# A change to a kernel

A Trainium2 kernel in raw Bass. Each change is traced through the code before it is run; then its result is given, and at the end why.

## The inputs

From the reference program:

~~~python
D_MODEL = 1024
BATCH = 1
SEQ = 512
DEPTH = 2
CHUNK = 64
N_META = 16
EPS = 1e-6
GLA_HEADS = 4
GLA_DV = D_MODEL // 2 // GLA_HEADS
GLA_DK = GLA_DV // 2
GLA_LOWRANK = 16
GLA_TAU = 16.0
FOX_DH = 64
FOX_HEADS = D_MODEL // 2 // FOX_DH
Q_BLOCK = 128
FORGET_BIAS_INIT = 4.0
D_FF = 128 * (-(-8 * D_MODEL // (3 * 128)))
CONV_W = 3
GLA_WIDTH = GLA_HEADS * GLA_DV
FOX_WIDTH = FOX_HEADS * FOX_DH
MIX_WIDTH = GLA_WIDTH + FOX_WIDTH
IN_SIZES = (GLA_HEADS * GLA_DK, GLA_HEADS * GLA_DK, GLA_WIDTH, GLA_WIDTH, GLA_LOWRANK,
            FOX_WIDTH, FOX_WIDTH, FOX_WIDTH, FOX_HEADS)
N_IN = sum(IN_SIZES)
DEPTH_2 = 1
N_HEADS = 8
HEAD_DIM = 128
ATTN_WIDTH = N_HEADS * HEAD_DIM
N_IDX_HEADS = 8
IDX_DIM = 64
TOPK_MAX = 256
CONV_WIDTH = D_MODEL
CONV_K = 3
D_FF_2 = ((8 * D_MODEL // 3 + 255) // 256) * 256
IDX_SCALE = (N_IDX_HEADS ** -0.5) * (IDX_DIM ** -0.5)
PROJ_WIDTH = int(sum(_PROJ_SIZES))
PROJ_SPLITS = [int(s) for s in np.cumsum(_PROJ_SIZES)[:-1]]
def setup_inputs(seed=0):
    out = dict(first_inputs(seed))
    for name, value in second_inputs(seed + 1).items():
        if name != "x":
            out[name + "_2"] = value
    return out
def setup_inputs(seed=0):
    import zlib
    import numpy as np
    out = dict(_drawn_inputs(seed))
    spreads = {}
    factors = {'gla_norm': 3.904, 'norm_mix_g_2': 2.725, 'norm_ffn_g_2': 11.273, 'norm_final_g_2': 8.027}
    for name, (base, spread) in spreads.items():
        noise = np.random.default_rng([zlib.crc32(name.encode()), seed]).standard_normal(out[name].shape)
        drawn = base * np.exp(spread * noise) if base else spread * noise
        out[name] = __import__('jax').numpy.asarray(drawn.astype(out[name].dtype))
    for name, factor in factors.items():
        out[name] = (out[name] * factor).astype(out[name].dtype)
    return out
~~~

## The kernel

This version passes the check below. Parts that the changes do not touch are left out, as marked.

~~~python
from collections import deque
from contextlib import ExitStack
from itertools import zip_longest
import numpy as np
import concourse.bass as bass
from concourse import mybir
F32 = mybir.dt.float32
F32R = mybir.dt.float32r
BF16 = mybir.dt.bfloat16
ALU = mybir.AluOpType
ACT = mybir.ActivationFunctionType
AX = mybir.AxisListType
D = 1024
L = 528
NM = 16
# ... lines 16 to 19 left out
TOK = [(0, 16), (16, 128), (144, 128), (272, 128), (400, 128)]
FULL = [(0, 0, 264), (1, 264, 264)]
REAL = [(0, 16, 512)]
TAPS = [(0, 12, 258), (1, 270, 258)]
HALVES = [(0, 272), (272, 256)]
# ... lines 25 to 27 left out
QSCALE = 128 ** -0.5
# ... lines 29 to 35 stand in the diff
    def fm(role, name, layer, c0, nk=8, k0=0, cols=128):
        out.append(((name, layer, k0, nk, [(c0, cols)]), role))
    def tm(role, name, layer, c0, cols):
        step = 1024 // cols
# ... lines 40 to 98 left out
    cols, at = [], 0
    def add(key, name, index, n):
        nonlocal at
        VEC[key] = at
        cols.append((name, index, n))
        at += -(-n // 128)
# ... lines 105 to 120 left out
PLAN = tiles()
ROLE = [role for _, role in PLAN]
SIZE = [nk * sum(n for _, n in cols) for (_, _, _, nk, cols), _ in PLAN]
WIDE = [sum(n for _, n in cols) for (_, _, _, _, cols), _ in PLAN]
# ... lines 125 to 134 left out
def schedule():
# ... lines 136 to 138 left out
    done = set()
    def step(*what):
        steps.append(what)
# ... lines 142 to 151 left out
        later = [("rest", i, q) for i in rests for q in range(REST_PARTS.get(ROLE[i][0], 1))]
# ... lines 153 to 201 left out
        nk = PLAN[i][0][3]
# ... lines 203 to 234 left out
        for _ in fg:
# ... lines 236 to 245 left out
        for _ in back:
            pass
        state["spread"] = False
    def attention(l):
# ... lines 250 to 277 left out
        def bg():
# ... lines 279 to 293 left out
                yield "blocked"
# ... lines 295 to 303 stand in the diff
            for v in range(4):
                step("go", l, v)
                yield
                yield
                step("gn", l, v)
# ... lines 309 to 312 left out
            while ("fq", l, 0) not in done:
# ... lines 314 to 345 stand in the diff
        def last():
            for _ in range(8):
                yield from fm()
        run(last())
    def ffn_conv(l):
        step("pads", l)
        def fg():
            for half in range(2):
                for jj in range(11):
                    first = half + jj == 0
# ... lines 356 to 456 left out
    def mix():
        for _ in range(16):
            yield from fm()
    run(mix())
    ffn_gate()
    step("rms", ("final",))
# ... lines 463 to 469 stand in the diff
    for s in STEPS:
# ... lines 471 to 481 left out
SPLIT_DONE = {}
# ... lines 483 to 509 left out
def first_of_stage(role):
# ... lines 511 to 520 stand in the diff
    return ap.rearrange("p a b -> p (a b)")
# ... lines 522 to 525 left out
class Tally:
    def __init__(self, sem):
        self.sem, self.n = sem, 0
    def one(self):
        self.n += 1
        return self.sem, 1
class Signals:
    def __init__(self, nc, ctx):
        def new(name):
            return ctx.enter_context(nc.semaphore(name))
# ... lines 536 to 548 stand in the diff
        self.rms_ln, self.act = new("rms_ln"), new("act")
        self.tm_act = new("tm_act")
# ... lines 551 to 558 stand in the diff
        self.d_hi, self.d_exp, self.d_pt, self.attn = new("d_hi"), new("d_exp"), new("d_pt"), new("attn")
        self.sig_a, self.m_hi = new("sig_a"), new("m_hi")
        self.w_lo, self.a_lo, self.sq_dve, self.dve = new("w_lo"), new("a_lo"), new("sq_dve"), new("dve")
        self.psum, self.tm_dve, self.rtok, self.mid = new("psum"), new("tm_dve"), new("rtok"), new("mid")
# ... lines 563 to 571 stand in the diff
        self.d_lo, self.d_max, self.d_last, self.d_norm = new("d_lo"), new("d_max"), new("d_last"), new("d_norm")
        self.mixed, self.m_lo, self.final = new("mixed"), new("m_lo"), new("final")
        self.consts, self.pool, self.sq_pool = new("consts"), new("pool"), new("sq_pool")
        self.kzero, self.idxzero, self.vzero = new("kzero"), new("idxzero"), new("vzero")
class Memory:
    def __init__(self, nc, ctx, nvec):
        def sb(name, shape, dt=F32, c=ctx):
            return c.enter_context(nc.sbuf_tensor(name, shape, dt))
# ... lines 580 to 589 left out
        self.ident = sb("ident", [128, 128])
        self.identb = sb("identb", [128, 128], BF16)
        self.trimask = sb("trimask", [128, 128])
        self.trib = sb("trib", [128, 128], BF16)
# ... lines 594 to 599 stand in the diff
        self.G = [ctx.enter_context(nc.psum_tensor(f"G{i}", [128, 2, 512], F32)) for i in range(2)]
        self.X = ctx.enter_context(nc.psum_tensor("X", [128, 4, 512], F32))
        with ExitStack() as c:
            self.mixT = sb("mixT", [128, 8, L], F32, c)
# ... lines 604 to 606 left out
            self.gk = sb("gk", [128, 5, 256], F32, c)
# ... lines 608 to 615 stand in the diff
            self.gate = self.S[:, :, :, :].rearrange("p a b c -> p (a b c)")[:, 0:4 * L].rearrange("p (a t) -> p a t", a=4)
            with ExitStack() as cg:
# ... lines 618 to 630 stand in the diff
            self.Hs = sb("Hs", [128, 2, L + 2], F32, c)
            self.Av = sb("Av", [128, 4, L], F32, c)
        with ExitStack() as c:
            self.masks = [sb(f"mask{i}", [128, 4 + TOK[i + 1][0] + 128], F32, c) for i in range(4)]
# ... lines 635 to 668 left out
    def vc(self, key, j=0, n=1):
        c = VEC[key] + j
        return self.vec[:, c:c + n]
# ... lines 672 to 674 left out
        parts, g = parts_of(ROLE[i]), self.G[BANK[i]]
# ... lines 676 to 682 left out
def pe_program(nc, m, s):
    e = nc.tensor
    X = m.X
# ... lines 686 to 718 left out
        nk, n = PLAN[i][0][3], len(SPLIT_DONE[i])
# ... lines 720 to 722 left out
        role, g, parts = ROLE[i], BANK[i], parts_of(ROLE[i])
        nk, k0, w = PLAN[i][0][3], PLAN[i][0][2], WIDE[i]
# ... lines 725 to 727 left out
        xh, xl, t0 = operand(role)
# ... lines 729 to 752 left out
        nk = 1024 // cols
# ... lines 754 to 773 left out
        t0 = TOK[j][0]
        for kk in range(nk):
# ... lines 776 to 803 left out
        for j, (t0, _) in enumerate(TOK):
            done = e.matmul(X[:, 2, 2 * j:2 * j + 1], m.rbc[:, t0:t0 + 128], m.ident[:, 0:1], start=True, stop=True)
        done.then_inc(s.rtok_mm, 1)
    BLOCKS = ((0,), (1, 2), (3, 4))
# ... lines 808 to 813 left out
        mt = TOK[BLOCKS[bk][0]][1]
# ... lines 815 to 821 left out
        mt = TOK[BLOCKS[bk][0]][1]
# ... lines 823 to 847 left out
    def go(l, v):
        pr, (lo, n) = v // 2, HALVES[v % 2]
# ... lines 850 to 853 left out
        for c in range(9):
            t0, nt = (0, 16) if c == 0 else (16 + 64 * (c - 1), 64)
            if lo <= t0 < lo + n:
                for hh in range(2):
# ... lines 858 to 860 left out
                    if t0 + nt == lo + n:
                        done.then_inc(s.go, 1)
    def gn(l, v):
        n = HALVES[v % 2][1]
        if v == 0:
            e.wait_ge(s.gdec_exp, l + 1)
            e.wait_ge(s.tm_act, 3 * TM_NTH["fv", l])
        else:
            e.wait_ge(s.gn_ln, 4 * l + v)
# ... lines 870 to 935 stand in the diff
        for i in range(4):
            t0 = TOK[i + 1][0]
            done = e.transpose(X[:, 2, 8 * i:8 * i + 8], m.tmpn[64:72, 1, t0:t0 + 128], m.ident[64:72, 64:72])
        done.then_inc(s.iw, 1)
    def iscore(i, h):
# ... lines 941 to 943 left out
        end = TOK[i + 1][0] + 128
# ... lines 945 to 950 left out
        parts = [(0, 0, end)] if end <= 512 else FULL
# ... lines 952 to 970 left out
        end, hb = TOK[i + 1][0] + 128, h % 2
# ... lines 972 to 977 left out
        parts = [(0, 0, end)] if end <= 512 else FULL
# ... lines 979 to 997 left out
# ... lines 998 to 1004 stand in the diff
            parts[kind](*args)
def act_program(nc, m, s, XT):
    e = nc.scalar
    X = m.X
    own = Tally(s.act)
    table = {"set": None}
    BLOCKS = ((0,), (1, 2), (3, 4))
# ... lines 1012 to 1023 left out
        e.activation(out, h, ACT.Copy, scale=g).then_inc(s.a_hi, 1)
# ... lines 1025 to 1037 left out
        t0 = NM if key == ("ffn2",) else 0
        operand_high(m.aH[:, j, t0:L], m.hT[:, j, t0:L], m.vc(key if len(key) == 2 else "ffn2", j))
    def sq(key, j):
        t0 = NM if key in (("ffn2",), ("final",)) else 0
# ... lines 1042 to 1052 left out
        t0 = NM if key in (("ffn2",), ("final",)) else 0
        ps, out = (X[:, 0, 0:512], m.rbc[:, t0:L]) if t0 else (X[:, 0:2, 0:264], halves(m.rbc[:, :]))
        e.wait_ge(s.rms_mm, RMS["rms", key])
        lnexp()
        e.activation(out, ps, ACT.Ln, scale=1.0 / D, bias=m.epsc[:, 0:1]).then_inc(*own.one())
        e.wait_ge(own.sem, own.n)
        e.activation(out, out, ACT.Exp, scale=-0.5).then_inc(s.rms, 1)
# ... lines 1060 to 1066 left out
        one, both = (m.tmpn[:, 0, NM:L], m.rbc) if j == 0 else (m.tmpn[:, 1, NM:L], m.tmpn[:, 2, :])
# ... lines 1068 to 1080 left out
        e.activation(r1, ln1, ACT.Exp, scale=-1.0).then_inc(s.rms_ln, 1)
# ... lines 1082 to 1085 left out
        e.activation(r1, ln1, ACT.Exp, scale=-0.5).then_inc(s.rms_ln, 1)
    def tmout(i, j):
# ... lines 1088 to 1097 left out
        ps = token_major_bank(m, i, j)[:, 0:WIDE[i]]
        out, r = token_major_out(m, role, j), m.rtok[:, j:j + 1]
        if j == 0 and role[0] in ("fv", "vv"):
            if role[0] == "vv":
                e.wait_ge(s.vzero, 1)
            else:
                e.wait_ge(s.kzero, role[1] + 1)
            out, ps, r = out[0:16], ps[0:16], r[0:16]
        e.activation(out, ps, ACT.Copy, scale=r).then_inc(s.tm_act, 1)
    def rest(i, q):
        role = ROLE[i]
# ... lines 1109 to 1125 stand in the diff
            g, sg = m.gate[:, h % 2, :], m.gate[:, 2 + h % 2, :]
            lnexp()
            if q == 0:
# ... lines 1129 to 1131 left out
                e.activation(sg, g, ACT.Exp, scale=-1.0).then_inc(*own.one())
# ... lines 1133 to 1138 left out
        elif role[0] == "up":
            _, l, half, jj, which = role
# ... lines 1141 to 1228 left out
        mt, w = TOK[js[0]][1], 256 * len(js)
# ... lines 1230 to 1234 left out
        e.activation(tv, tv, ACT.Exp, scale=-1.0).then_inc(*own.one())
        e.wait_ge(own.sem, own.n)
        e.activation(tv, tv, ACT.Ln, bias=m.ones[0:mt, 0:1]).then_inc(s.gz_ln, 1)
    def gb(l, bk):
        n = 3 * l + bk + 1
        js = BLOCKS[bk]
        mt, w = TOK[js[0]][1], 256 * len(js)
# ... lines 1242 to 1245 left out
    def gdec(l):
        e.wait_ge(s.gdec, l + 1)
        lnexp()
        e.activation(flat(m.dec[:, :, :]), X[:, 2, 0:16], ACT.Exp, scale=1.0 / 16).then_inc(s.gdec_exp, 1)
    def go(l, v):
        n = HALVES[v % 2][1]
        e.wait_ge(s.go, 8 * l + 2 * v + 2)
        if v:
            e.wait_ge(s.gn, 4 * l + v)
# ... lines 1255 to 1261 stand in the diff
        lnexp()
        e.activation(r, X[:, 2:4, 0:n], ACT.Ln, scale=1.0 / 128, bias=m.epsc[:, 0:1]).then_inc(s.gn_ln, 1)
        e.wait_ge(s.gn_ln, 4 * l + v + 1)
        e.activation(r, r, ACT.Exp, scale=-0.5).then_inc(s.gn_exp, 1)
    def fsum(l):
        e1 = m.mixT[0:8, 6, :]
        e.wait_ge(s.fsum, 3 * l + 1)
        lnexp()
        e.activation(e1, m.ffT[:, :], ACT.Abs).then_inc(*own.one())
        e.wait_ge(own.sem, own.n)
# ... lines 1272 to 1310 stand in the diff
        ps = X[:, 2 * b, 0:end] if end <= 512 else X[:, 2 * b:2 * b + 2, 0:264]
        out = m.rel[:, b, 0:end] if end <= 512 else halves(m.rel[:, b, :])
        e.wait_ge(s.iscore, n + 2 - n % 2)
        if n >= 2:
            e.wait_ge(s.scored, n - 1)
        e.activation(out, ps, ACT.Relu).then_inc(s.relu, 1)
    def dt(n):
        nt = min(n % 4 + 2, 4)
# ... lines 1319 to 1322 left out
    def ds(n):
        end = TOK[n % 4 + 1][0] + 128
        row, sc = m.Sb2[n % 2][:, 0:end], m.sm2[:, :, n % 8]
        e.wait_ge(s.d_max, n + 1)
        lnexp()
        e.activation(row, row, ACT.Exp, bias=sc[:, 0:1], scale=-1.0, accum_out=sc[:, 2:3]).then_inc(s.d_exp, 1)
    def do(n):
        h, i = divmod(n, 4)
        e.wait_ge(s.do, n + 1)
        e.activation(m.attnT[:, h, 128 * i:128 * i + 128], X[:, 3, 0:128], ACT.Copy).then_inc(s.attn, 1)
    for j in range(1, 8, 2):
# ... lines 1334 to 1340 stand in the diff
            parts[kind](*args)
# ... lines 1342 to 1349 left out
def dve_program(nc, m, s):
    e = nc.vector
    X = m.X
    own = Tally(s.dve)
    BLOCKS = ((0,), (1, 2), (3, 4))
# ... lines 1355 to 1367 left out
        t0 = NM if key == ("ffn2",) else 0
# ... lines 1369 to 1399 left out
        t0 = NM if key in (("ffn2",), ("final",)) else 0
# ... lines 1401 to 1423 left out
        ps = token_major_bank(m, i, j)[:, 0:WIDE[i]]
        e.tensor_scalar(token_major_out(m, role, j), ps, m.rtok[:, j:j + 1], None, ALU.mult).then_inc(s.tm_dve, 1)
    def scaled(i, out, rows=slice(0, 128), by=None):
        parts = parts_of(ROLE[i])
        lo, hi = parts[0][1], parts[-1][1] + parts[-1][2]
        rb, ps, out = split_view(m.rbc[rows, lo:hi], parts), m.psum(i, rows), split_view(out, parts)
# ... lines 1430 to 1432 left out
    def evac(i):
# ... lines 1434 to 1492 left out
        elif role[0] == "ya":
            d = m.sga[:, role[1], :]
            e.wait_ge(s.sig_a, role[1] + 1)
            e.tensor_tensor(d, d, m.psum(i), ALU.mult).then_inc(s.psum, 1)
# ... lines 1497 to 1502 left out
    def rest(i, q):
# ... lines 1504 to 1512 stand in the diff
            e.wait_ge(s.q_hi, 4 * l + p + 1)
            e.tensor_tensor(m.qL[:, p % 2, :], m.tmpn[:, 2, :], m.qH[:, p % 2, :].bitcast(F32),
                            ALU.subtract).then_inc(s.q_lo, 1)
        elif role[0] == "gr":
            l, h = role[1:]
            mx = m.mixT[:, h, :]
# ... lines 1519 to 1526 left out
        elif role[0] == "up":
            _, l, half, jj, which = role
# ... lines 1529 to 1619 left out
        mt, w = TOK[js[0]][1], 256 * len(js)
# ... lines 1621 to 1627 left out
        mt, w = TOK[js[0]][1], 256 * len(js)
# ... lines 1629 to 1657 left out
    def gn(l, v):
        lo, n = HALVES[v % 2]
# ... lines 1660 to 1663 left out
        for hh in range(2):
            h = 2 * (v // 2) + hh
            e.scalar_tensor_tensor(out=m.mixT[:, h, lo:lo + n], in0=X[:, hh, 0:n], scalar=m.vc(("gla", l), h),
                                   in1=m.Sb[:, hh, 0:n], op0=ALU.mult, op1=ALU.mult).then_inc(s.mix_gla, 1)
    def fsum(l):
        e1, e2 = m.mixT[0:8, 6, :], m.mixT[0:8, 7, :]
        e.wait_ge(s.psum, NTH["evac", AT["ffglr", l]])
        e.tensor_scalar(m.ffT[:, :], m.ffT[:, :], m.vec[0:8, VEC["bf", l]:VEC["bf", l] + 1], None,
                        ALU.add).then_inc(s.fsum, 1)
        e.wait_ge(s.fsum_ln, l + 1)
        e.scalar_tensor_tensor(out=e2, in0=m.ffT[:, :], scalar=0.0, in1=e1, op0=ALU.min,
# ... lines 1675 to 1731 stand in the diff
    def iscore(i, h):
        n, b = 8 * i + h, h % 2
        end = TOK[i + 1][0] + 128
        sc, w = m.masks[i][:, 4:4 + end], m.wtok[:, i, h:h + 1]
# ... lines 1736 to 1743 left out
    def itri(i):
        end = TOK[i + 1][0] + 128
# ... lines 1746 to 1748 left out
    def top(i, r):
        end, b = TOK[i + 1][0] + 128, r % 2
# ... lines 1751 to 1760 left out
        end = TOK[i + 1][0] + 128
# ... lines 1762 to 1771 left out
    def ds(n):
        i, b = n % 4, n % 2
        end = TOK[i + 1][0] + 128
        ps = X[:, 0, 0:end] if end <= 512 else X[:, 0:2, 0:264]
        sv = m.Sb2[b][:, 0:end] if end <= 512 else halves(m.Sb2[b])
        nv = m.masks[i][:, 4:4 + end] if end <= 512 else halves(m.masks[i][:, 4:4 + end])
# ... lines 1778 to 1782 left out
        e.tensor_tensor_reduce(sv, ps, nv, 1.0, 3e38, ALU.add, ALU.min, m.sm2[:, 0:1, n % 8]).then_inc(s.d_max, 1)
    def dn(n):
        end = TOK[n % 4 + 1][0] + 128
        row, sc = m.Sb2[n % 2][:, 0:end], m.sm2[:, :, n % 8]
        e.wait_ge(s.d_exp, n + 1)
        e.reciprocal(sc[:, 3:4], sc[:, 2:3]).then_inc(*own.one())
        e.wait_ge(own.sem, own.n)
# ... lines 1790 to 1797 stand in the diff
def pool_program(nc, m, s, CS):
    e = nc.gpsimd
    own = Tally(s.pool)
    before = [own.sem, 0]
# ... lines 1802 to 1804 left out
    def constant(t, first, base=None, value=None, op=None):
        ordered()
        e.memset(t, first).then_inc(*own.one())
        before[:] = [own.sem, own.n]
        if op is not None:
            ordered()
            e.affine_select(out=t, in_=t, compare_op=op, fill=value, base=base, pattern=[[-1, 128]],
                            channel_multiplier=1).then_inc(*own.one())
            before[:] = [own.sem, own.n]
    def sq(key, j):
        if not adds_on_pool(key, j):
            return
        t0 = NM if key in (("ffn2",), ("final",)) else 0
# ... lines 1818 to 1820 left out
        e.tensor_tensor(acc, acc, m.tmpn[:, 1 + j % 2, t0:L], ALU.add).then_inc(s.sq_pool, 1)
        before[:] = [s.sq_pool, n]
    def zeros(l):
# ... lines 1824 to 1838 stand in the diff
        e.wait_ge(s.fsum, 3 * l + 3)
# ... lines 1840 to 1851 stand in the diff
            constant(m.masks[i][:, 0:4], 1e38)
        ordered()
        e.memset(m.masks[3][:, 0:4], 1e38).then_inc(s.idxzero, 1)
# ... lines 1855 to 1865 left out
    constant(m.trib[:, :], 0.0, 0, BIG, ALU.is_ge)
    constant(m.after[:, :], 1.0, 0, 0.0, ALU.is_gt)
    constant(m.after[64:128, 0:64], 0.0)
    constant(m.ones[:, :], 1.0)
# ... lines 1870 to 1875 stand in the diff
    parts = {"sq": sq, "zeros": zeros, "fsum": fsum, "sums": sums, "idxpads": idxpads, "rtok": rtok}
# ... lines 1877 to 1879 left out
def sp_program(nc, m, s, W, XT, MT, VE, WAU, OUT):
    e = nc.sync
    offs, at = [], 0
# ... lines 1883 to 1895 left out
    def pads(l):
# ... lines 1897 to 1912 left out
    parts = {"split": split, "pads": pads, "store": store}
# ... lines 1914 to 1928 left out
    parts = []
    for name, layer, k0, nk, cols in chunk_plan():
# ... lines 1931 to 1933 left out
        at = 0
# ... lines 1935 to 1943 left out
    at = 0
# ... lines 1945 to 1970 left out
    sums = nc.dram_tensor("sums", (2, 8, L), F32, kind="Internal").ap()
# ... lines 1972 to 1974 left out
~~~

## The check

Each version is built for the chip and then run in the instruction-level simulator with its race detector on. The run must end, and the outputs must be finite and agree with the reference within bounds. A version can fail by a data race, a semaphore race, a deadlock, NaN or inf, wrong values, a read of memory that it has not written, or a refusal by the build. The simulator fills memory that was never written with NaN and refuses most reads of bytes that still belong to an earlier tile.

## Change 1, to the kernel above

~~~diff
--- before.py
+++ after.py
@@ -29,7 +29,7 @@
 IDX_SCALE = (8 ** -0.5) * (64 ** -0.5)
 TOPK = 132
 GATES = 3
-RATE_STATE, RATE_OUT, RATE_FOX, RATE_INDEX, RATE_HEADS = 0.5, 0.75, 1.2, 0.33, 0.62
+RATE_STATE, RATE_OUT, RATE_FOX, RATE_INDEX, RATE_HEADS = 0.5, 0.75, 0.8, 0.33, 0.62
 LNEXP = "natural_log_exp_and_others"
 def tiles():
     out = []
@@ -295,9 +295,8 @@
             for c in range(9):
                 step("gst", l, c)
                 yield
-            step("fzero", l)
-            step("sums", l, 0)
-            step("sums", l, 1)
+            for h in range(4):
+                step("sums", l, h)
             while ("fv", l) not in done:
                 yield "blocked"
             done.add("state")
@@ -314,32 +313,51 @@
                 yield "blocked"
             for _ in range(3):
                 yield
-            for s in range(45):
-                p, u = divmod(s, 10)
-                if s < 40:
+            for w in range(18):
+                p, i = w // 4, w % 4 + 1
+                if w < 16:
                     while ("fq", l, p) not in done:
                         yield "blocked"
-                    step("fs", l, p, u)
-                    if u in (4, 9) and p < 3:
-                        step("sums", l, 2 * p + 2 + u // 9)
-                    if u == 9:
+                    step("fs", l, w)
+                    if i == 1 and 1 <= p < 3:
+                        step("sums", l, 2 * p + 2)
+                        step("sums", l, 2 * p + 3)
+                    if i == 4:
                         done.add(("pair", p))
-                if s >= 13 and s % 10 == 3:
-                    step("fnorm", l, s // 10 - 1)
-                yield
-                if 2 <= s < 42:
-                    step("fo", l, *divmod(s - 2, 10))
-                if s >= 12 and s % 10 == 2:
-                    step("fss", l, s // 10 - 1)
-                yield
-                if 1 <= s < 41:
-                    step("ft", l, *divmod(s - 1, 10))
-                if s >= 11 and s % 10 == 1:
-                    step("fsq", l, s // 10 - 1)
-                if s >= 13 and s % 10 == 3:
-                    step("ftail", l, s // 10 - 1)
-                    done.add(("mix", 3 + s // 10))
-                yield
+                yield
+                if 1 <= w < 17:
+                    step("ft", l, w - 1, 0)
+                yield
+                if i == 3 and p:
+                    step("nsum", l, p - 1, 1)
+                    yield
+                if 2 <= w:
+                    step("fo", l, w - 2)
+                if w < 16:
+                    step("fn", l, w, 0)
+                yield
+                if i == 3 and p:
+                    step("ftail", l, p - 1)
+                    done.add(("mix", 3 + p))
+                if 1 <= w < 17:
+                    step("ft", l, w - 1, 1)
+                if w < 16:
+                    step("fn", l, w, 1)
+                    if i == 3:
+                        step("fmeta", l, w)
+                yield
+                if i == 1 and p:
+                    step("ft", l, w - 1, 2)
+                    yield
+                if i == 2 and p:
+                    step("nsq", l, p - 1)
+                    yield
+                    step("nsum", l, p - 1, 0)
+                    yield
+            step("nsum", l, 3, 1)
+            yield
+            step("ftail", l, 3)
+            done.add(("mix", 7))
         done.difference_update([x for x in done if x in ("state", "out") or x[0] in ("pair", "mix")])
         run(fg(), bg(), lambda: RATE_FOX if "out" in done else RATE_OUT if "state" in done else RATE_STATE)
         step("mixin", l, 7)
@@ -463,7 +481,7 @@
     for j in range(8):
         step("store", j)
     return steps
-REST_PARTS = {"fk": 2, "gr": 3, "cc": 2, "cb": 2}
+REST_PARTS = {"gr": 3, "cc": 2, "cb": 2}
 STEPS = schedule()
 def ordinals():
     n, out = {}, {}
@@ -511,10 +529,10 @@
     return (role[0] in ("ffglr", "ki") or (role[0] in ("part", "out") and role[2] == 0)
             or (role[0] == "up" and role[2:] == (0, 0, 0)) or (role[0] in ("down", "d2") and role[-1] == 0)
             or (role[0] in ("yc", "ya", "mo") and role[1] == 0) or role == ("u2", 0, 0))
-def fox_unit(l, p, u):
-    return (4 * l + p) * 10 + u
-def fox_last(l, p, u):
-    return 2 * (4 * l + p) + (u + 1) // 5
+def fox_round(l, w, r):
+    return 9 * (4 * l + w // 4) + 2 * (w % 4) + r
+def fox_rounds(w):
+    return 3 if w % 4 == 3 else 2
 def halves(ap):
     return ap.rearrange("p (a b) -> p a b", a=2)
 def flat(ap):
@@ -536,13 +554,13 @@
         self.ring = [new(f"ring{i}") for i in range(NR)]
         self.inputs, self.alpha, self.meta2, self.out = new("inputs"), new("alpha"), new("meta2"), new("out")
         self.x = [new(f"x{j}") for j in range(8)]
-        self.csum, self.negc = new("csum"), [new("negc0"), new("negc1")]
+        self.csum, self.negc = new("csum"), [new(f"negc{i}") for i in range(4)]
         self.chunk = new("chunk")
         self.rms_mm, self.rtok_mm = new("rms_mm"), new("rtok_mm")
         self.gz, self.gb, self.gdec, self.gst = new("gz"), new("gb"), new("gdec"), new("gst")
         self.go, self.gn, self.tm_mm = new("go"), new("gn"), new("tm_mm")
         self.ft, self.fs = new("ft"), new("fs")
-        self.fo, self.ftail = new("fo"), new("ftail")
+        self.fo, self.nsum = new("fo"), new("nsum")
         self.iw, self.iscore = new("iw"), new("iscore")
         self.dt, self.ds, self.do = new("dt"), new("ds"), new("do")
         self.w_hi, self.a_hi, self.square, self.rms = new("w_hi"), new("a_hi"), new("square"), new("rms")
@@ -551,8 +569,8 @@
         self.k_hi, self.q_hi = new("k_hi"), new("q_hi")
         self.gz_ln, self.gb_exp, self.gdec_exp = new("gz_ln"), new("gb_exp"), new("gdec_exp")
         self.sigm, self.go_sq, self.gn_ln, self.gn_exp = new("sigm"), new("go_sq"), new("gn_ln"), new("gn_exp")
-        self.f_exp, self.f_pt, self.fnorm_sq, self.fnorm_exp = new("f_exp"), new("f_pt"), new("fnorm_sq"), new("fnorm_exp")
-        self.mix_fox, self.fsum_ln = new("mix_fox"), new("fsum_ln")
+        self.f_exp, self.f_pt, self.f_out = new("f_exp"), new("f_pt"), new("f_out")
+        self.nsq, self.n_ln, self.n_exp, self.fsum_ln = new("nsq"), new("n_ln"), new("n_exp"), new("fsum_ln")
         self.conv0, self.gate, self.hid_hi = new("conv0"), new("gate"), new("hid_hi")
         self.mid_sq, self.qi_hi, self.ki_hi, self.relu = new("mid_sq"), new("qi_hi"), new("ki_hi"), new("relu")
         self.z_hi, self.sig_b, self.conv2 = new("z_hi"), new("sig_b"), new("conv2")
@@ -563,9 +581,8 @@
         self.mid_sum = new("mid_sum")
         self.k_lo, self.q_lo = new("k_lo"), new("q_lo")
         self.la, self.kd, self.state, self.mix_gla, self.gated_mix = new("la"), new("kd"), new("state"), new("mix_gla"), new("gated_mix")
-        self.fzero = new("fzero")
-        self.fsum, self.f_max, self.f_last, self.f_recip, self.f_out = new("fsum"), new("f_max"), new("f_last"), new("f_recip"), new("f_out")
-        self.fnorm, self.fnorm_sum = new("fnorm"), new("fnorm_sum")
+        self.fsum, self.f_max, self.f_norm, self.mix_fox = new("fsum"), new("f_max"), new("f_norm"), new("mix_fox")
+        self.f_meta = new("f_meta")
         self.taps, self.gated, self.hid_lo = new("taps"), new("gated"), new("hid_lo")
         self.qi_lo, self.ki_lo, self.wtok, self.scored = new("qi_lo"), new("ki_lo"), new("wtok"), new("scored")
         self.top, self.mask, self.prod, self.z_in, self.z_lo = new("top"), new("mask"), new("prod"), new("z_in"), new("z_lo")
@@ -594,6 +611,7 @@
         self.after = sb("after", [128, 128])
         self.ones = sb("ones", [128, 128])
         self.ind2 = sb("ind2", [128, 2])
+        self.both = sb("both", [128, 128])
         self.epsc = sb("epsc", [128, 1])
         self.tmpn = sb("tmpn", [128, 3, L])
         self.gains = sb("gains", [128, 8])
@@ -608,8 +626,8 @@
             self.fv = sb("fv", [128, 5, 512], F32, c)
             self.qH = sb("qH", [128, 2, L], F32R, c)
             self.qL = sb("qL", [128, 2, L], F32R, c)
-            self.kH = sb("kH", [128, 4, L], F32R, c)
-            self.kL = sb("kL", [128, 4, L], F32R, c)
+            self.kH = sb("kH", [128, 2, L], F32R, c)
+            self.kL = sb("kL", [128, 2, L], F32R, c)
             self.S = sb("S", [128, 9, 2, 128], F32, c)
             self.dec = sb("dec", [128, 2, 8], F32, c)
             self.gt = flat(self.gk[:, :, :])[:, 0:2 * L].rearrange("p (a t) -> p a t", a=2)
@@ -618,13 +636,11 @@
                 self.la = sb("la", [128, 5, 256], F32, cg)
                 self.gv = sb("gv", [128, 5, 512], F32, cg)
             with ExitStack() as cf:
-                self.negc = sb("negc", [128, 2, L], F32, cf)
-                self.Sb = sb("Sb", [128, 2, L], F32, cf)
-                self.PT = sb("PT", [128, 2, 5, 128], F32, cf)
-                self.ot = sb("ot", [128, 2, 5, 128], F32, cf)
-                self.osq = sb("osq", [128, 5, 128], F32, cf)
+                self.negc = sb("negc", [128, 4, L], F32, cf)
+                self.Sb = sb("Sb", [128, 4, L], F32, cf)
+                self.PT = sb("PT", [128, 4, 5, 128], F32, cf)
+                self.osq = sb("osq", [128, L], F32, cf)
                 self.sm = sb("sm", [128, 8, 8], F32, cf)
-                self.ss = sb("ss", [128, 10], F32, cf)
         with ExitStack() as c:
             self.hidH = sb("hidH", [128, 11, L], F32R, c)
             self.hidL = sb("hidL", [128, 11, L], F32R, c)
@@ -870,66 +886,78 @@
         e.wait_ge(s.go_sq, 4 * l + v + 1)
         e.matmul(X[:, 2, 0:n], m.ones[:, :], m.gt[:, 0, 0:n], start=True, stop=True)
         e.matmul(X[:, 3, 0:n], m.ones[:, :], m.gt[:, 1, 0:n], start=True, stop=True).then_inc(s.gn, 1)
-    def ft(l, p, u):
-        i, b, n = u % 5, u % 2, fox_unit(l, p, u)
-        e.wait_ge(s.f_exp, n + 1)
-        if (p, u) == (0, 0):
+    def fs(l, w):
+        p, i, n = w // 4, w % 4 + 1, 16 * l + w
+        t0 = TOK[i][0]
+        if i == 1:
+            e.wait_ge(s.k_lo, 4 * l + p + 1)
+            e.wait_ge(s.q_lo, 4 * l + p + 1)
+        if w == 0:
+            e.wait_ge(s.mix_gla, 8 * l + 8)
+        else:
+            e.wait_ge(s.f_max, 2 * n)
+        if i == 4:
+            e.wait_ge(s.f_meta, 2 * (4 * l + p) + 2)
+        pieces = [(t0, 0, t0 + 128, 0) if i < 4 else (t0, NM, 512, 0)]
+        if i == 1:
+            pieces.append((0, 0, NM, 144))
+        if i == 3:
+            pieces.append((TOK[4][0], 0, NM, 400))
+        for tq, lo, nk, at in pieces:
+            for c, (a, k) in enumerate(((m.qH, m.kH), (m.qH, m.kL), (m.qL, m.kH))):
+                for hh in range(2):
+                    r = slice(64 * hh, 64 * hh + 64)
+                    e.matmul(X[:, hh, at:at + nk], a[r, p % 2, tq:tq + 128], k[r, p % 2, lo:lo + nk], start=(c == at == 0),
+                             stop=(c == 2 and at == 400), skip_group_check=True)
+        diagonal = [(NM, 128)] * (i == 1) + [(144, NM) if i == 1 else (t0 if i < 4 else t0 - NM, 128)]
+        for at, mt in diagonal:
+            for hh in range(2):
+                done = e.matmul(X[:, hh, at:at + mt], m.identb[:, :], m.trib[:, 0:mt], start=False, stop=True,
+                                skip_group_check=True)
+                if (at, mt) == diagonal[-1]:
+                    done.then_inc(s.fs, 1)
+    def ft(l, w, r):
+        i, n, t = w % 4 + 1, 16 * l + w, fox_round(l, w, r)
+        if r < 2:
+            e.wait_ge(s.f_norm, 2 * n + r + 1)
+        if (w, r) == (0, 0):
             e.wait_ge(s.gn_ln, 4 * l + 4)
         else:
-            e.wait_ge(s.f_pt, n)
-        for j in range(i + 1):
-            o = X[:, 2, 128 * j:128 * j + 128] if j < 4 else X[:, 1, 0:128]
-            done = e.transpose(o, m.Sb[:, b, TOK[j][0]:TOK[j][0] + 128], m.ident[:, :])
+            e.wait_ge(s.f_pt, t)
+        if r < 2:
+            tiles = [(r, 144)] * (i == 1) + [(r, TOK[j][0]) for j in range(min(i + 1, 4))]
+        else:
+            tiles = [(hh, TOK[4][0]) for hh in range(2)]
+        for q, (hh, at) in enumerate(tiles):
+            done = e.transpose(X[:, 2, 128 * q:128 * q + 128], m.Sb[:, 2 * (n % 2) + hh, at:at + 128], m.ident[:, :])
         done.then_inc(s.ft, 1)
-    def fs(l, p, u):
-        hh, i = divmod(u, 5)
-        n, (t0, mt) = fox_unit(l, p, u), TOK[i]
-        end = t0 + mt
-        if i == 0:
-            e.wait_ge(s.k_lo, 2 * (4 * l + p) + hh + 1)
-        if u == 0:
-            e.wait_ge(s.q_lo, 4 * l + p + 1)
-        if (p, u) == (0, 0):
-            e.wait_ge(s.mix_gla, 8 * l + 8)
-        else:
-            e.wait_ge(s.f_max, n)
-        if i == 4 and fox_last(l, p, u) > 1:
-            e.wait_ge(s.f_last, fox_last(l, p, u) - 1)
-        if p and u == 4:
-            e.wait_ge(s.mix_fox, 4 * l + p)
-        parts = [(0, 0, end)] if end <= 512 else FULL
-        kk = 2 * (p % 2) + hh
-        for c, (a, k) in enumerate(((m.qH, m.kH), (m.qH, m.kL), (m.qL, m.kH))):
-            for bank, lo, nn in parts:
-                e.matmul(X[:, bank, 0:nn], a[:, p % 2, t0:t0 + 128], k[:, kk, lo:lo + nn], start=(c == 0), stop=False,
-                         skip_group_check=True)
-        dl = t0 - parts[-1][1]
-        e.matmul(X[:, parts[-1][0], dl:dl + mt], m.identb[:, :], m.trib[:, 0:mt], start=False, stop=True,
-                 skip_group_check=True).then_inc(s.fs, 1)
-    def fo(l, p, u):
-        hh, i = divmod(u, 5)
-        n, b = fox_unit(l, p, u), u % 2
-        c = slice(128 * p + 64 * hh, 128 * p + 64 * hh + 64)
-        if (p, u) == (0, 0):
+    def fo(l, w):
+        p, i, n = w // 4, w % 4 + 1, 16 * l + w
+        if w == 0:
             e.wait_ge(s.tm_act, 3 * TM_NTH["fv", l])
             e.wait_ge(s.tm_dve, 2 * TM_NTH["fv", l])
             e.wait_ge(s.gn_ln, 4 * l + 4)
         else:
             e.wait_ge(s.f_out, n)
-        e.wait_ge(s.f_pt, n + 1)
-        if i == 4:
-            e.wait_ge(s.f_last, fox_last(l, p, u))
-        for j in range(i + 1):
-            done = e.matmul(X[:, 3, 0:64], m.PT[:, b, j, :], m.fv[:, j, c], start=(j == 0), stop=(j == i))
-        done.then_inc(s.fo, 1)
-    def ftail(l, p):
-        e.wait_ge(s.fnorm, 4 * l + p + 1)
-        e.wait_ge(s.f_max, fox_unit(l, p + 1, 3) + 1 if p < 3 else fox_unit(l, 3, 9) + 1)
-        e.wait_ge(s.f_last, fox_last(l, p, 9))
-        for j, (t0, _) in enumerate(TOK):
-            o = X[:, 0, t0:t0 + 128] if t0 < 272 else X[:, 1, t0 - 272:t0 - 144]
-            done = e.transpose(o, m.osq[:, j, :], m.ident[:, :])
-        done.then_inc(s.ftail, 1)
+        if i == 1 and p:
+            e.wait_ge(s.n_ln, 2 * (4 * l + p))
+        e.wait_ge(s.f_pt, fox_round(l, w, fox_rounds(w) - 1) + 1)
+        at = NM if i == 1 else 0
+        tiles = [(0, 0, 0, NM, True, True)] * (i == 1)
+        tiles += [(j, j + (i == 1), at, 128, j == 0, j == i) for j in range(i + 1)]
+        for q, (j, t, at, nq, first, last) in enumerate(tiles):
+            for hh in range(2):
+                c = 128 * p + 64 * hh
+                done = e.matmul(X[64 * hh:64 * hh + 64, 3, at:at + nq], m.fv[:, j, c:c + 64],
+                                m.PT[:, 2 * (n % 2) + hh, t, 0:nq], start=first, stop=last)
+                if q == len(tiles) - 1:
+                    done.then_inc(s.fo, 1)
+    def nsum(l, p, q):
+        if q == 0:
+            e.wait_ge(s.nsq, 4 * l + p + 1)
+        else:
+            e.wait_ge(s.n_ln, 2 * (4 * l + p) + 1)
+        e.matmul(X[:, 3, 0:264], m.both[:, :], m.osq[:, 264 * q:264 * q + 264], start=True, stop=True).then_inc(s.nsum, 1)
     def iw():
         e.wait_ge(s.psum, NTH["evac", AT["ki",]])
         e.wait_ge(s.mid, 1)
@@ -998,7 +1026,7 @@
     e.wait_ge(s.inputs, 32)
     e.wait_ge(s.consts, 1)
     parts = {"mm": mm, "tm": tm, "rms": rms, "rmsmid": rmsmid, "rtok": rtok, "gz": gz, "gb": gb, "gdec": gdec, "gst": gst,
-             "go": go, "gn": gn, "ft": ft, "fs": fs, "fo": fo, "ftail": ftail, "iw": iw, "is": iscore, "dt": dt, "ds": ds,
+             "go": go, "gn": gn, "ft": ft, "fs": fs, "fo": fo, "nsum": nsum, "iw": iw, "is": iscore, "dt": dt, "ds": ds,
              "do": do}
     for kind, *args in STEPS:
         if kind in parts:
@@ -1109,17 +1137,14 @@
         if role[0] == "fk":
             l, p = role[1:]
             e.wait_ge(s.psum, NTH["evac", i])
-            if p == 0:
-                e.wait_ge(s.kzero, l + 1)
-            r, kk = slice(64 * q, 64 * q + 64), 2 * (p % 2) + q
             if p >= 2:
-                e.wait_ge(s.fs, fox_unit(l, p - 2, 5 * q + 4) + 1)
-            e.activation(m.kH[r, kk, :], m.tmpn[r, 1, :], ACT.Copy).then_inc(s.k_hi, 1)
+                e.wait_ge(s.fs, 8 * (4 * l + p - 1))
+            e.activation(m.kH[:, p % 2, :], m.tmpn[:, 1, :], ACT.Copy).then_inc(s.k_hi, 1)
         elif role[0] == "fq":
             l, p = role[1:]
             e.wait_ge(s.psum, NTH["evac", i])
             if p >= 2:
-                e.wait_ge(s.fs, fox_unit(l, p - 2, 9) + 1)
+                e.wait_ge(s.fs, 8 * (4 * l + p - 1))
             e.activation(m.qH[:, p % 2, :], m.tmpn[:, 2, :], ACT.Copy).then_inc(s.q_hi, 1)
         elif role[0] == "gr":
             l, h = role[1:]
@@ -1255,7 +1280,7 @@
         e.activation(m.gt[:, :, 0:n], X[:, 0:2, 0:n], ACT.Square).then_inc(s.go_sq, 1)
     def gn(l, v):
         n = HALVES[v % 2][1]
-        r = m.Sb[:, :, 0:n]
+        r = m.Sb[:, 0:2, 0:n]
         if v:
             e.wait_ge(s.mix_gla, 8 * l + 2 * v)
         e.wait_ge(s.gn, 4 * l + v + 1)
@@ -1272,39 +1297,47 @@
         e.activation(e1, e1, ACT.Exp, scale=-1.0).then_inc(*own.one())
         e.wait_ge(own.sem, own.n)
         e.activation(e1, e1, ACT.Ln, bias=m.ones[0:8, 0:1]).then_inc(s.fsum_ln, 1)
-    def ft(l, p, u):
-        i, b, n = u % 5, u % 2, fox_unit(l, p, u)
-        nt = min(i + 1, 4)
-        e.wait_ge(s.ft, n + 1)
-        if n % 40 >= 2:
-            e.wait_ge(s.fo, n - 1)
-        e.activation(flat(m.PT[:, b, 0:nt, :]), X[:, 2, 0:128 * nt], ACT.Copy).then_inc(s.f_pt, 1)
-    def fs(l, p, u):
-        i, b, n = u % 5, u % 2, fox_unit(l, p, u)
-        t0, mt = TOK[i]
-        row, sc = m.Sb[0:mt, b, 0:t0 + mt], m.sm[0:mt, :, n % 8]
-        e.wait_ge(s.f_max, n + 1)
+    def ft(l, w, r):
+        i, n, t = w % 4 + 1, 16 * l + w, fox_round(l, w, r)
+        b = 2 * (n % 2)
+        e.wait_ge(s.ft, t + 1)
+        if w >= 2:
+            e.wait_ge(s.fo, 2 * n - 2)
+        if r < 2:
+            nt = 3 if i == 1 else min(i + 1, 4)
+            e.activation(flat(m.PT[:, b + r, 0:nt, :]), X[:, 2, 0:128 * nt], ACT.Copy).then_inc(s.f_pt, 1)
+        else:
+            e.activation(m.PT[:, b:b + 2, 4, :], halves(X[:, 2, 0:256]), ACT.Copy).then_inc(s.f_pt, 1)
+    def fs(l, w):
+        i, n = w % 4 + 1, 16 * l + w
         lnexp()
-        e.activation(row, row, ACT.Exp, bias=sc[:, 0:1], scale=-1.0, accum_out=sc[:, 2:3]).then_inc(s.f_exp, 1)
-    def fsq(l, p):
-        e.wait_ge(s.f_out, fox_unit(l, p, 9) + 1)
+        for hh in range(2):
+            row, sc = m.Sb[:, 2 * (n % 2) + hh, :], m.sm[:, :, 2 * (n % 4) + hh]
+            e.wait_ge(s.f_max, 2 * n + hh + 1)
+            if i == 1:
+                e.activation(row[0:16, 144:160], row[0:16, 144:160], ACT.Exp, bias=sc[0:16, 4:5], scale=-1.0,
+                             accum_out=sc[0:16, 5:6]).then_inc(*own.one())
+            main = row[:, 0:TOK[i][0] + 128]
+            e.activation(main, main, ACT.Exp, bias=sc[:, 0:1], scale=-1.0, accum_out=sc[:, 2:3]).then_inc(s.f_exp, 1)
+    def fo(l, w):
+        p, i, n = w // 4, w % 4 + 1, 16 * l + w
+        lo, nq = (0, 144) if i == 1 else TOK[i]
+        e.wait_ge(s.fo, 2 * n + 2)
+        e.activation(m.mixT[:, 4 + p, lo:lo + nq], X[:, 3, 0:nq], ACT.Copy).then_inc(s.f_out, 1)
+    def nsq(l, p):
+        e.wait_ge(s.f_out, 16 * l + 4 * p + 4)
         if p:
-            e.wait_ge(s.ftail, 4 * l + p)
-        e.activation(flat(m.osq[:, :, :]), flat(m.ot[:, p % 2, :, :]), ACT.Square).then_inc(s.fnorm_sq, 1)
-    def fss(l, p):
-        e.wait_ge(s.fnorm_sum, 4 * l + p + 1)
+            e.wait_ge(s.mix_fox, 4 * l + p)
+        e.activation(m.osq[:, :], m.mixT[:, 4 + p, :], ACT.Square).then_inc(s.nsq, 1)
+    def nsum(l, p, q):
+        n = 2 * (4 * l + p) + q + 1
+        row = m.osq[:, 264 * q:264 * q + 264]
+        e.wait_ge(s.nsum, n)
         lnexp()
-        e.activation(m.ss[:, :], m.ss[:, :], ACT.Ln, scale=1.0 / 64, bias=m.epsc[:, 0:1]).then_inc(*own.one())
-        e.wait_ge(own.sem, own.n)
-        e.activation(m.ss[:, :], m.ss[:, :], ACT.Exp, scale=-0.5).then_inc(s.fnorm_exp, 1)
-    def ftail(l, p):
-        e.wait_ge(s.ftail, 4 * l + p + 1)
-        for hf, (lo, n) in enumerate(HALVES):
-            done = e.activation(m.mixT[:, 4 + p, lo:lo + n], X[:, hf, 0:n], ACT.Copy, scale=m.vc(("fox", l), p))
-            if hf == 0:
-                done.then_inc(*own.one())
-            else:
-                done.then_inc(s.mix_fox, 1)
+        e.activation(row, X[:, 3, 0:264], ACT.Ln, scale=1.0 / 64, bias=m.epsc[:, 0:1]).then_inc(s.n_ln, 1)
+        if q:
+            e.wait_ge(s.n_ln, n)
+            e.activation(m.osq[:, :], m.osq[:, :], ACT.Exp, scale=-0.5).then_inc(s.n_exp, 1)
     def iscore(i, h):
         n, b = 8 * i + h, h % 2
         end = TOK[i + 1][0] + 128
@@ -1334,7 +1367,7 @@
         e.dma_start(m.hT[:, j, NM:L], XT[128 * j:128 * j + 128, :]).then_inc(s.x[j], 16)
     parts = {"split": split, "prep": prep, "sq": sq, "rms": rms, "prepmid": prepmid, "rmsmid": rmsmid, "tmout": tmout,
              "rest": rest, "evac": evac, "mixin": mixin, "attin": attin, "gz": gz, "gb": gb, "gdec": gdec,
-             "go": go, "gn": gn, "fsum": fsum, "ft": ft, "fs": fs, "fsq": fsq, "fss": fss, "ftail": ftail, "is": iscore, "dt": dt,
+             "go": go, "gn": gn, "fsum": fsum, "ft": ft, "fs": fs, "fo": fo, "nsq": nsq, "nsum": nsum, "is": iscore, "dt": dt,
              "ds": ds, "do": do}
     for kind, *args in STEPS:
         if kind in parts:
@@ -1504,9 +1537,8 @@
         role = ROLE[i]
         if role[0] == "fk":
             l, p = role[1:]
-            r, kk = slice(64 * q, 64 * q + 64), 2 * (p % 2) + q
-            e.wait_ge(s.k_hi, 2 * (4 * l + p) + q + 1)
-            e.tensor_tensor(m.kL[r, kk, :], m.tmpn[r, 1, :], m.kH[r, kk, :].bitcast(F32),
+            e.wait_ge(s.k_hi, 4 * l + p + 1)
+            e.tensor_tensor(m.kL[:, p % 2, :], m.tmpn[:, 1, :], m.kH[:, p % 2, :].bitcast(F32),
                             ALU.subtract).then_inc(s.k_lo, 1)
         elif role[0] == "fq":
             l, p = role[1:]
@@ -1675,57 +1707,53 @@
                                op1=ALU.subtract).then_inc(s.fsum, 1)
         e.wait_ge(s.fsum, 3 * l + 2)
         e.tensor_tensor_scan(m.ffT[:, :], e2, e2, 0.0, ALU.add, ALU.bypass).then_inc(s.fsum, 1)
-    def fzero(l):
-        e.wait_ge(s.gst, 9 * l + 9)
-        e.memset(m.ot[:, :, 0, :], 0.0).then_inc(s.fzero, 1)
-    def ft(l, p, u):
-        i, b, n = u % 5, u % 2, fox_unit(l, p, u)
-        sc = m.sm[0:TOK[i][1], :, n % 8]
-        if i == 4:
-            e.wait_ge(s.ft, n + 1)
-            e.wait_ge(s.fo, n - 1)
-            e.tensor_copy(m.PT[:, b, 4, :], X[:, 1, 0:128]).then_inc(s.f_last, 1)
-        e.wait_ge(s.f_exp, n + 1)
-        e.reciprocal(sc[:, 3:4], sc[:, 2:3]).then_inc(s.f_recip, 1)
-    def fs(l, p, u):
-        hh, i = divmod(u, 5)
-        b, n = u % 2, fox_unit(l, p, u)
-        t0, mt = TOK[i]
-        end = t0 + mt
-        ps = X[0:mt, 0, 0:end] if end <= 512 else X[0:mt, 0:2, 0:264]
-        sv = m.Sb[0:mt, b, 0:end] if end <= 512 else halves(m.Sb[0:mt, b, :])
-        nv = m.negc[0:mt, hh, 0:end] if end <= 512 else halves(m.negc[0:mt, hh, :])
-        sc = m.sm[0:mt, :, n % 8]
-        e.wait_ge(s.fs, n + 1)
-        if i == 0:
-            e.wait_ge(s.negc[hh], 16 * (4 * l + p + 1))
-        if n % 40 >= 2:
-            e.wait_ge(s.ft, n - 1)
-        else:
-            e.wait_ge(s.mix_gla, 8 * l + 8)
-        e.tensor_tensor_reduce(sv, ps, nv, 1.0, 3e38, ALU.add, ALU.min, sc[:, 0:1]).then_inc(s.f_max, 1)
-    def fo(l, p, u):
-        hh, i = divmod(u, 5)
-        n = fox_unit(l, p, u)
-        mt, sc = TOK[i][1], m.sm[0:TOK[i][1], :, n % 8]
-        e.wait_ge(s.fo, n + 1)
-        e.wait_ge(s.f_recip, n + 1)
-        if u == 0:
-            if p >= 2:
-                e.wait_ge(s.fnorm, 4 * l + p - 1)
+    def fs(l, w):
+        p, i, n = w // 4, w % 4 + 1, 16 * l + w
+        b, end = 2 * (n % 2), TOK[i][0] + 128
+        for hh in range(2):
+            row, sc, nv = m.Sb[:, b + hh, :], m.sm[:, :, 2 * (n % 4) + hh], m.negc[:, 2 * (p % 2) + hh, :]
+            e.wait_ge(s.fs, 2 * n + hh + 1)
+            if i == 1:
+                e.wait_ge(s.negc[2 * (p % 2) + hh], 16 * (2 * l + p // 2 + 1))
+            if w >= 2:
+                e.wait_ge(s.ft, fox_round(l, w - 2, 2 if fox_rounds(w - 2) == 3 else hh) + 1)
             else:
-                e.wait_ge(s.fzero, l + 1)
-        e.tensor_scalar(m.ot[0:mt, p % 2, i, 64 * hh:64 * hh + 64], X[0:mt, 3, 0:64], sc[:, 3:4], None,
-                        ALU.mult).then_inc(s.f_out, 1)
-    def fss(l, p):
-        q3 = flat(m.osq[:, :, :]).rearrange("p (a b) -> p a b", b=64)
-        e.wait_ge(s.fnorm_sq, 4 * l + p + 1)
-        e.tensor_reduce(m.ss[:, :], q3, AX.X, ALU.add).then_inc(s.fnorm_sum, 1)
-    def fnorm(l, p):
-        o3 = flat(m.ot[:, p % 2, :, :]).rearrange("p (a b) -> p a b", b=64)
-        q3 = flat(m.osq[:, :, :]).rearrange("p (a b) -> p a b", b=64)
-        e.wait_ge(s.fnorm_exp, 4 * l + p + 1)
-        e.tensor_tensor(q3, o3, m.ss[:, :].unsqueeze(2).broadcast_to([128, 10, 64]), ALU.mult).then_inc(s.fnorm, 1)
+                e.wait_ge(s.mix_gla, 8 * l + 8)
+            if i == 1:
+                e.tensor_tensor_reduce(row[0:16, 144:160], X[0:16, hh, 144:160], nv[0:16, 0:16], 1.0, 3e38, ALU.add, ALU.min,
+                                       sc[0:16, 4:5]).then_inc(*own.one())
+            if i == 4:
+                e.wait_ge(s.f_meta, 2 * (4 * l + p) + hh + 1)
+                e.tensor_tensor_reduce(row[:, NM:L], X[:, hh, 0:512], nv[:, NM:L], 1.0, sc[:, 1:2], ALU.add, ALU.min,
+                                       sc[:, 0:1]).then_inc(s.f_max, 1)
+            else:
+                e.tensor_tensor_reduce(row[:, 0:end], X[:, hh, 0:end], nv[:, 0:end], 1.0, 3e38, ALU.add, ALU.min,
+                                       sc[:, 0:1]).then_inc(s.f_max, 1)
+    def fmeta(l, w):
+        p, n = w // 4, 16 * l + w
+        for hh in range(2):
+            later, sl = m.Sb[:, 2 * ((n + 1) % 2) + hh, :], m.sm[:, :, 2 * ((n + 1) % 4) + hh]
+            e.wait_ge(s.fs, 2 * n + hh + 1)
+            e.wait_ge(s.ft, fox_round(l, w - 1, hh) + 1)
+            e.tensor_tensor_reduce(later[:, 0:16], X[:, hh, 400:416], m.negc[:, 2 * (p % 2) + hh, 0:16], 1.0, 3e38, ALU.add,
+                                   ALU.min, sl[:, 1:2]).then_inc(s.f_meta, 1)
+    def fn(l, w, hh):
+        i, n = w % 4 + 1, 16 * l + w
+        row, sc = m.Sb[:, 2 * (n % 2) + hh, :], m.sm[:, :, 2 * (n % 4) + hh]
+        main = row[:, 0:TOK[i][0] + 128]
+        e.wait_ge(s.f_exp, 2 * n + hh + 1)
+        if i == 1:
+            e.reciprocal(sc[0:16, 6:7], sc[0:16, 5:6]).then_inc(*own.one())
+        e.reciprocal(sc[:, 3:4], sc[:, 2:3]).then_inc(*own.one())
+        e.wait_ge(own.sem, own.n)
+        if i == 1:
+            e.tensor_scalar(row[0:16, 144:160], row[0:16, 144:160], sc[0:16, 6:7], None, ALU.mult).then_inc(*own.one())
+        e.tensor_scalar(main, main, sc[:, 3:4], None, ALU.mult).then_inc(s.f_norm, 1)
+    def ftail(l, p):
+        mx = m.mixT[:, 4 + p, :]
+        e.wait_ge(s.n_exp, 4 * l + p + 1)
+        e.scalar_tensor_tensor(out=mx, in0=mx, scalar=m.vc(("fox", l), p), in1=m.osq[:, :], op0=ALU.mult,
+                               op1=ALU.mult).then_inc(s.mix_fox, 1)
     def iw():
         e.wait_ge(s.iw, 1)
         e.tensor_scalar(flat(m.wtok[:, :, :]), X[:, 2, 0:32], IDX_SCALE, None, ALU.mult).then_inc(s.wtok, 1)
@@ -1790,8 +1818,8 @@
         e.tensor_scalar(row, row, sc[:, 3:4], None, ALU.mult).then_inc(s.d_norm, 1)
     parts = {"split": split, "gains": gains, "prep": prep, "prepmid": prepmid, "mixin": mixin, "attin": attin, "sq": sq,
              "rmsmid": rmsmid, "rtok": rtok, "tmout": tmout, "evac": evac, "rest": rest, "normed": normed, "store": store,
-             "pads": pads, "gz": gz, "gb": gb, "gst": gst, "gn": gn, "fsum": fsum, "fzero": fzero, "ft": ft, "fs": fs, "fo": fo,
-             "fss": fss, "fnorm": fnorm, "iw": iw, "is": iscore, "itri": itri, "top": top, "mask": mask, "dt": dt, "ds": ds, "dn": dn}
+             "pads": pads, "gz": gz, "gb": gb, "gst": gst, "gn": gn, "fsum": fsum, "fs": fs, "fmeta": fmeta, "fn": fn, "ftail": ftail,
+             "iw": iw, "is": iscore, "itri": itri, "top": top, "mask": mask, "dt": dt, "ds": ds, "dn": dn}
     for kind, *args in STEPS:
         if kind in parts:
             parts[kind](*args)
@@ -1824,15 +1852,8 @@
         if l:
             e.wait_ge(s.chunk, AT["down", l - 1, 1, 7] + 1)
         constant(m.glrT[32:64, :], 1.0)
-        constant(m.fv[:, 0, :], 0.0)
-        for b in range(2):
-            for hh in range(2):
-                r = slice(64 - 64 * hh, 128 - 64 * hh)
-                constant(m.kH[r, 2 * b + hh, :].bitcast(F32), 0.0)
-                if (b, hh) != (1, 1):
-                    constant(m.kL[r, 2 * b + hh, :].bitcast(F32), 0.0)
         ordered()
-        e.memset(m.kL[0:64, 3, :].bitcast(F32), 0.0).then_inc(s.kzero, 1)
+        e.memset(m.fv[:, 0, :], 0.0).then_inc(s.kzero, 1)
         before[:] = [s.kzero, l + 1]
     def fsum(l):
         ordered()
@@ -1840,12 +1861,13 @@
         e.dma_start(CS[l], m.ffT[:, :]).then_inc(s.csum, 16)
     def sums(l, h):
         p = h // 2
-        if h < 2:
+        if p < 2:
             e.wait_ge(s.csum, 16 * (l + 1))
             e.wait_ge(s.gst, 9 * l + 9)
         else:
-            e.wait_ge(s.f_max, fox_unit(l, p - 1, 5 * (h % 2) + 4) + 1)
-        e.dma_start(m.negc[:, h % 2, :], CS[l, h:h + 1, :].broadcast_to([128, L])).then_inc(s.negc[h % 2], 16)
+            e.wait_ge(s.f_max, 8 * (4 * l + p - 1))
+        b = 2 * (p % 2) + h % 2
+        e.dma_start(m.negc[:, b, :], CS[l, h:h + 1, :].broadcast_to([128, L])).then_inc(s.negc[b], 16)
     def idxpads():
         e.wait_ge(s.chunk, AT["down", 1, 1, 7] + 1)
         for i in range(3):
@@ -1870,6 +1892,9 @@
     constant(m.ind2[:, :], 0.0)
     constant(m.ind2[0:64, 0:1], 1.0)
     constant(m.ind2[64:128, 1:2], 1.0)
+    constant(m.both[:, :], 0.0)
+    constant(m.both[0:64, 0:64], 1.0)
+    constant(m.both[64:128, 64:128], 1.0)
     ordered()
     e.memset(m.epsc[:, :], EPS).then_inc(s.consts, 1)
     before[:] = [s.consts, 1]
~~~

### Trace

1. Hunks in order.
   - `RATE_FOX` goes from 1.2 to 0.8.
   - `fzero` is dropped and four `sums` are issued. The fox loop becomes 18 trips over (pair, block), with `fs, ft, fo, fn, fmeta, nsq, nsum, ftail`. `fk` loses its two rest parts.
   - `fox_round` counts 9 rounds a pair. Semaphores: `negc` x4, `nsum`, `nsq`, `n_ln`, `n_exp`, `f_norm`, `f_meta`.
   - Memory: new `both`; `kH/kL` 4 to 2 slots; `negc`, `Sb`, `PT` doubled; `ot`, `ss` gone; `osq` is [128, L].
   - PE: `fs` on banks 0/1, `ft` on bank 2, `fo` and `nsum` on bank 3. ACT, DVE and Pool bodies follow, along with the parts tables.

2. Space. `kH/kL` give back 2·2·528·4 = 8448 B. `negc` +4224, `Sb` +4224, `PT` +5120, `ot` −5120, `osq` −448, `ss` −40, `both` +512. The mixer scope grows by 24 B and the other scopes by 512 B. The full total lies in left-out lines, and growth is negligible.

3. Aliasing of `cf` with `cg`. `la` is 0..5120 and `gv` 5120..15360. New `negc` is 0..8448, `Sb` 8448..16896, `PT` from 16896. Does `negc` overwrite live `gv`? `sums` with p<2 waits `gst >= 9*l+9`, the last state matmul. `gn` writes `Sb[:, 0:2, 0:n]` only after `go`, issued after all `gst`. Slots 2 and 3 are first written by DVE after `mix_gla 8*l+8`. Closed on the printed lines.

4. PE `fs`, pair 0. i=1: pieces (16, 0, 144, at 0) and (0, 0, 16, at 144). `start=(c == at == 0)` is true once per bank. By the Trainium skill's PSUM page this clears the bank's bits, so columns 144:160 are overwritten at c=0 and then accumulate. i=3: columns 0:400, then 400:416 for block 4's meta keys. i=4: keys 16..528 in columns 0:512, a full bank. Diagonals land at 16, 144 (i=1), 144, 272 and 384, each the block's own keys. Head 0 goes to bank 0 and head 1 to bank 1, so the two row tiles never share a bank.

5. `fs` counts. Two increments a block on the last diagonal. DVE waits `2n+hh+1`. PE waits `f_max >= 2n` before the next block, and `f_meta >= 2*(4l+p)+2` for i=4, which protects columns 400:416. At w=3: f_max 6, f_meta 2, both produced by steps before w=3. At w=15 of layer 0: 30 and 8, likewise.

6. Does `fmeta` write a row still in use? At w=2 it writes columns 0:16 of slots 2 and 3, which hold w=1. It waits `ft >= fox_round(w-1,hh)+1`: 3, then 4. Those rounds are issued earlier in the same trip. It also fills `sm` field 1 for n+1, awaited through `f_meta` before the i=4 reduce. That reduce passes `sc[:,1:2]` as its initial scalar, a per-partition pointer, where older calls had 3e38. The Trainium skill's Vector pages allow [P,1] scalars, but whether this builder method takes one is not printed. The minimum then covers all 528 keys.

7. Unwritten bytes in i=1's transpose of columns 144:272? Only rows 0:16 of 144:160 are fresh. n is a multiple of 4, so the slots are 0 and 1. `gn` v=0 wrote `Sb[:, 0:2, 0:272]`, and later i=3 wrote 0:400. All values are finite. Partitions 16 up of `PT[t=0]` meet `fv[:,0]` rows that `zeros` cleared, giving exact zero. The same holds for columns 0:128 as key tile 0. Other blocks: i=2 needs 0:272 and writes it; i=3 0:400; i=4 0:16 from `fmeta` plus 16:528. Closed.

8. Rounds. A pair has 2+2+2+3 = 9. i=1 uses three tiles (144, 0, 16) and ACT copies nt=3; i=2 three; i=3 four; i=4 four, then round 2 copies both heads' tile 4 by `halves(X[:, 2, 0:256])`. PE waits `f_pt >= t` before reusing bank 2. DVE `fs` waits `ft` of w-2, round 2 when that block has three: at w=5 it asks 9, issued at w=4. ACT `ft` waits `fo >= 2n-2`, both heads of n-2, issued one trip earlier. The last, w=16, issues `ft(15,0..2)` and w=17 issues `fo(15)`. No cycle.

9. `fo`. i=1: group 0:16 from t=0 opens and closes, then 16:144 from t=1,2. A second start clears bits but not data, so columns 0:16 survive. Heads sit in partitions 0:64 and 64:128, separate quadrants. ACT copies 0:144, then 144, 272, 400, covering 528 tokens. Bank 3 reuse: `fo` waits `f_out >= n`, and at i=1 with p>0 also `n_ln >= 2*(4l+p)`, both `nsum` halves of p-1.

10. Norm. `nsq` waits `f_out` 4p+4 and, from p=1, `mix_fox`, so `osq` is free. `nsum` 0 follows `nsq`; `nsum` 1 follows the Ln of half 0. That Ln writes 0:264 while PE reads 264:528, which is disjoint. The Exp waits both. `both` is block-diagonal ones, ordered before `epsc` and `consts`. `ftail` waits `n_exp`, multiplies once, and gives one `mix_fox` a pair as before. `mixin`'s body is left out; its count stays consistent.

11. Keys and bias rows. `kH` reuse waits `fs >= 8*(4l+p-1)`, i.e. pair p-2 complete: p=2 gives 8. `k_lo` counts one a pair. The removed `kzero` wait for `kH` in layer 1: ACT still waits `psum` of the fk evacuation, behind that chunk's matmuls on PE and hence behind the down matmuls. `sums` 4,5 wait `f_max` 8; `negc` values go 16, 32, 48, 64 per buffer, each later DMA behind DVE's use of the earlier one. Whether left-out lines hold further waits on `k_hi`/`k_lo` cannot be checked.

12. Own-tally increments without a wait: i=1's small reduce and Exp precede a main instruction whose semaphore the consumer awaits. The Trainium skill calls these queues strict FIFO, and each consumer waits the later instruction. In `fn`, both reciprocals are awaited before the multiplies. Closed.

13. Weighing. No printed line shows a missing order or an unset byte. The riskiest new access is `fmeta` writing into the next block's row, closed by `e.wait_ge(s.ft, fox_round(l, w - 1, hh) + 1)` and by the `f_meta` waits on DVE and PE. The pointer initial value and the left-out waits leave residual doubt. The forecast is a pass.

Verdict before the run: it passes the check (chance of passing: 77 in 100).

### Result

The version passed the check. It also gave the right result on a Trainium2 chip.

## Why change 1 passed

A near version deadlocked:

~~~text
DeadlockException: Deadlock detected!
simulate(): machine quiescent with 56 timeline(s) still parked — deadlock:
  core 0 I-1105: parked on SemWait { wait: SyncWait { sync_type: semaphore, id: 157, ant_name: Some("f_pt"), wait_mode: sem_ge_imm, wait_value: Some(3), wait_reg: None }, receive_overhead_ns: 29 }
  core 0 I-1124: parked on DeviceAcqui
~~~

From that version to this one (the hunks that bear on the fault; 3 others are left out):

~~~diff
--- before.py
+++ after.py
@@ -344,4 +344,6 @@
                 if w < 16:
                     step("fn", l, w, 1)
+                    if i == 3:
+                        step("fmeta", l, w)
                 yield
                 if i == 1 and p:
@@ -894,4 +897,6 @@
         else:
             e.wait_ge(s.f_max, 2 * n)
+        if i == 4:
+            e.wait_ge(s.f_meta, 2 * (4 * l + p) + 2)
         pieces = [(t0, 0, t0 + 128, 0) if i < 4 else (t0, NM, 512, 0)]
         if i == 1:
@@ -1718,11 +1723,6 @@
                 e.tensor_tensor_reduce(row[0:16, 144:160], X[0:16, hh, 144:160], nv[0:16, 0:16], 1.0, 3e38, ALU.add, ALU.min,
                                        sc[0:16, 4:5]).then_inc(*own.one())
-            if i == 3:
-                later, sl = m.Sb[:, 2 - b + hh, :], m.sm[:, :, 2 * ((n + 1) % 4) + hh]
-                e.wait_ge(s.ft, fox_round(l, w - 1, hh) + 1)
-                e.tensor_tensor_reduce(later[:, 0:16], X[:, hh, 400:416], nv[:, 0:16], 1.0, 3e38, ALU.add, ALU.min,
-                                       sl[:, 1:2]).then_inc(*own.one())
             if i == 4:
-                e.wait_ge(own.sem, own.n)
+                e.wait_ge(s.f_meta, 2 * (4 * l + p) + hh + 1)
                 e.tensor_tensor_reduce(row[:, NM:L], X[:, hh, 0:512], nv[:, NM:L], 1.0, sc[:, 1:2], ALU.add, ALU.min,
                                        sc[:, 0:1]).then_inc(s.f_max, 1)
@@ -1730,4 +1730,12 @@
                 e.tensor_tensor_reduce(row[:, 0:end], X[:, hh, 0:end], nv[:, 0:end], 1.0, 3e38, ALU.add, ALU.min,
                                        sc[:, 0:1]).then_inc(s.f_max, 1)
+    def fmeta(l, w):
+        p, n = w // 4, 16 * l + w
+        for hh in range(2):
+            later, sl = m.Sb[:, 2 * ((n + 1) % 2) + hh, :], m.sm[:, :, 2 * ((n + 1) % 4) + hh]
+            e.wait_ge(s.fs, 2 * n + hh + 1)
+            e.wait_ge(s.ft, fox_round(l, w - 1, hh) + 1)
+            e.tensor_tensor_reduce(later[:, 0:16], X[:, hh, 400:416], m.negc[:, 2 * (p % 2) + hh, 0:16], 1.0, 3e38, ALU.add,
+                                   ALU.min, sl[:, 1:2]).then_inc(s.f_meta, 1)
     def fn(l, w, hh):
         i, n = w % 4 + 1, 16 * l + w
~~~

The fragile point is where the meta-key reduce for the last block of a pair runs. It reads `X[:, hh, 400:416]` and overwrites columns 0:16 of the rows of block w-1, so it must wait for their transposes: at w=2, `ft >= 3`, then 4.

In the near version this wait sat inside DVE `fs`, before that head's `f_max`. DVE `fs(l, 2)` for head 1 held back `f_max` 6 until `ft` reached 4. PE `ft(l, 1, 1)` gives that only after `e.wait_ge(s.f_pt, t)` with t = 3. The third `f_pt` comes from ACT `ft(l, 1, 0)`, which stands behind ACT `fs(l, 2)`, and that waits for `f_max` 6. The cycle is closed. The message shows an instruction parked on `f_pt` at 3; placing it in `ft(l, 1, 1)` is likely.

The passing version issues `step("fmeta", l, w)` after the step `ft(l, w-1, 1)`. DVE `fs` then gives both maxima without that wait, ACT reaches its copy, and PE finishes both rounds. `e.wait_ge(s.f_meta, 2 * (4 * l + p) + 2)` still keeps PE from overwriting columns 400:416 too early. The deciding rule comes from the code's per-engine instruction order and is confirmed by the message: a wait must not depend on work queued behind something it holds back.

The trace in hindsight. The forecast was right. Step 6 decided it: it placed rounds 3 and 4 ahead of `fmeta` in the same trip. Steps 6 and 8 did not follow the ACT queue, where `fs(l, 2)` stands before the copy of `ft(l, 1, 0)`; that link is what made the near version stop.

The pass settles that the builder accepts the pointer initial value of step 6, and that the left-out lines behind steps 10 and 11 agree with the new counts. Step 11's argument about `kH` in layer 1 rested partly on left-out lines. The chip result was also right.

To carry over. When one engine's work overwrites a row that another engine still reads, follow the new wait through every engine's queue, and check that no link needs a signal the waiting instruction holds back.
